# Sliding-window scores: low-part key tile widened to two zero-padded planes in a new SBUF location, with its clearing and synchronisation

A Trainium2 kernel in raw Bass, reviewed for correctness before it was run.

## The reference

~~~python
import math
import jax, jax.numpy as jnp
from jax import lax
import numpy as np
D_MODEL = 1024
BATCH = 1
SEQ = 512
DEPTH = 1
HEAD_DIM = 64
FOX_HEADS = 8
SWA_Q_HEADS = 8
SWA_KV_HEADS = 2
SWA_GROUP = SWA_Q_HEADS // SWA_KV_HEADS
WINDOW = 128
Q_BLOCK = 128
ROPE_THETA = 10000.0
D_FF = -(-8 * D_MODEL // (3 * 256)) * 256
DEEPNORM_ALPHA = (2 * DEPTH) ** 0.25
DEEPNORM_BETA = (8 * DEPTH) ** -0.25
LN_EPS = 1e-5
FOX_W = FOX_HEADS * HEAD_DIM
SWA_QW = SWA_Q_HEADS * HEAD_DIM
SWA_KVW = SWA_KV_HEADS * HEAD_DIM
IN_COLS = 3 * FOX_W + FOX_HEADS + SWA_QW + 2 * SWA_KVW + 2 * D_MODEL
kernel_name = "fox_swa_sink_gated_hybrid_deepnorm"
def layer_norm(x, g, b):
    xf = x.astype(jnp.float32)
    mu = jnp.mean(xf, axis=-1, keepdims=True)
    var = jnp.mean(jnp.square(xf - mu), axis=-1, keepdims=True)
    y = (xf - mu) * lax.rsqrt(var + LN_EPS)
    return (y * g.astype(jnp.float32) + b.astype(jnp.float32)).astype(x.dtype)
def apply_rope(x, pos):
    half = x.shape[-1] // 2
    inv_freq = ROPE_THETA ** (-jnp.arange(0, half, dtype=jnp.float32) / half)
    ang = pos[:, None] * inv_freq[None, :]
    cos = jnp.cos(ang)[None, :, None, :]
    sin = jnp.sin(ang)[None, :, None, :]
    xf = x.astype(jnp.float32)
    x1, x2 = xf[..., :half], xf[..., half:]
    out = jnp.concatenate([x1 * cos - x2 * sin, x2 * cos + x1 * sin], axis=-1)
    return out.astype(x.dtype)
def forgetting_attention(q, k, v, log_f):
    B, S, H, dh = q.shape
    nb = S // Q_BLOCK
    scale = 1.0 / math.sqrt(dh)
    c = jnp.cumsum(log_f, axis=1)
    cT = jnp.transpose(c, (0, 2, 1))
    qb = jnp.transpose(q.reshape(B, nb, Q_BLOCK, H, dh), (1, 0, 2, 3, 4))
    cb = jnp.transpose(c.reshape(B, nb, Q_BLOCK, H), (1, 0, 3, 2))
    kpos = jnp.arange(S)
    def one_block(args):
        qi, ci, i = args
        s = jnp.einsum('bqhd,bkhd->bhqk', qi, k, preferred_element_type=jnp.float32) * scale
        bias = ci[..., :, None] - cT[:, :, None, :]
        qpos = i * Q_BLOCK + jnp.arange(Q_BLOCK)
        mask = kpos[None, :] <= qpos[:, None]
        logits = jnp.where(mask[None, None], s + bias, -jnp.inf)
        p = jax.nn.softmax(logits, axis=-1)
        return jnp.einsum('bhqk,bkhd->bqhd', p.astype(v.dtype), v)
    out = lax.map(one_block, (qb, cb, jnp.arange(nb)))
    return jnp.transpose(out, (1, 0, 2, 3, 4)).reshape(B, S, H, dh)
def sliding_window_sink_attention(q, k, v, sinks):
    B, S, Hq, dh = q.shape
    W = WINDOW
    nb = S // W
    scale = 1.0 / math.sqrt(dh)
    qb = q.reshape(B, nb, W, SWA_KV_HEADS, SWA_GROUP, dh)
    def banded(t):
        tb = t.reshape(B, nb, W, SWA_KV_HEADS, dh)
        prev = jnp.concatenate([jnp.zeros_like(tb[:, :1]), tb[:, :-1]], axis=1)
        return jnp.concatenate([prev, tb], axis=2)
    kk, vv = banded(k), banded(v)
    s = jnp.einsum('bnqhgd,bnkhd->bnhgqk', qb, kk, preferred_element_type=jnp.float32) * scale
    i = jnp.arange(W)[:, None]
    j = jnp.arange(2 * W)[None, :]
    diff = W + i - j
    key_abs = jnp.arange(nb)[:, None, None] * W + j[None] - W
    mask = (diff >= 0)[None] & (diff < WINDOW)[None] & (key_abs >= 0)
    s = jnp.where(mask[None, :, None, None], s, -jnp.inf)
    sink = sinks.astype(jnp.float32).reshape(SWA_KV_HEADS, SWA_GROUP)[None, None, :, :, None, None]
    m = jnp.maximum(jnp.max(s, axis=-1, keepdims=True), sink)
    e = jnp.exp(s - m)
    denom = jnp.sum(e, axis=-1, keepdims=True) + jnp.exp(sink - m)
    p = e / denom
    out = jnp.einsum('bnhgqk,bnkhd->bnqhgd', p.astype(v.dtype), vv)
    return out.reshape(B, S, Hq, dh)
def hybrid_mixer(x, w_in, b_forget, attn_sinks, w_o_fox, w_o_swa, w_out):
    B, S, _ = x.shape
    proj = jnp.einsum('bsd,dc->bsc', x, w_in)
    sizes = [FOX_W, FOX_W, FOX_W, FOX_HEADS, SWA_QW, SWA_KVW, SWA_KVW, D_MODEL, D_MODEL]
    idx = list(np.cumsum(sizes)[:-1])
    q_f, k_f, v_f, f_logit, q_s, k_s, v_s, g_f, g_s = jnp.split(proj, idx, axis=-1)
    log_f = jax.nn.log_sigmoid((f_logit + b_forget).astype(jnp.float32))
    o_f = forgetting_attention(q_f.reshape(B, S, FOX_HEADS, HEAD_DIM),
                               k_f.reshape(B, S, FOX_HEADS, HEAD_DIM),
                               v_f.reshape(B, S, FOX_HEADS, HEAD_DIM), log_f)
    o_f = jnp.einsum('bsc,cd->bsd', o_f.reshape(B, S, FOX_W), w_o_fox)
    pos = jnp.arange(S, dtype=jnp.float32)
    qs = apply_rope(q_s.reshape(B, S, SWA_Q_HEADS, HEAD_DIM), pos)
    ks = apply_rope(k_s.reshape(B, S, SWA_KV_HEADS, HEAD_DIM), pos)
    o_s = sliding_window_sink_attention(qs, ks, v_s.reshape(B, S, SWA_KV_HEADS, HEAD_DIM), attn_sinks)
    o_s = jnp.einsum('bsc,cd->bsd', o_s.reshape(B, S, SWA_QW), w_o_swa)
    merged = jax.nn.sigmoid(g_f) * o_f + jax.nn.sigmoid(g_s) * o_s
    return jnp.einsum('bsd,de->bse', merged, w_out)
def swiglu_ffn(x, w_gate, w_up, w_down):
    h = jax.nn.silu(jnp.einsum('bsd,df->bsf', x, w_gate)) * jnp.einsum('bsd,df->bsf', x, w_up)
    return jnp.einsum('bsf,fd->bsd', h, w_down)
def setup_inputs(seed: int = 0) -> dict:
    key = jax.random.key(seed)
    ks = jax.random.split(key, 16)
    L = DEPTH
    nrm = jax.random.normal
    x = nrm(ks[0], (BATCH, SEQ, D_MODEL), jnp.float32)
    col_scale = jnp.concatenate([
        jnp.ones((2 * FOX_W,), jnp.float32),
        jnp.full((FOX_W,), DEEPNORM_BETA, jnp.float32),
        jnp.ones((FOX_HEADS + SWA_QW + SWA_KVW,), jnp.float32),
        jnp.full((SWA_KVW,), DEEPNORM_BETA, jnp.float32),
        jnp.ones((2 * D_MODEL,), jnp.float32)])
    w_in = nrm(ks[1], (L, D_MODEL, IN_COLS), jnp.float32) * (D_MODEL ** -0.5) * col_scale
    b_forget = 1.0 + 0.1 * nrm(ks[2], (L, FOX_HEADS), jnp.float32)
    attn_sinks = 0.5 * nrm(ks[3], (L, SWA_Q_HEADS), jnp.float32)
    w_o_fox = nrm(ks[4], (L, FOX_W, D_MODEL), jnp.float32) * (FOX_W ** -0.5)
    w_o_swa = nrm(ks[5], (L, SWA_QW, D_MODEL), jnp.float32) * (SWA_QW ** -0.5)
    w_out = nrm(ks[6], (L, D_MODEL, D_MODEL), jnp.float32) * (D_MODEL ** -0.5) * DEEPNORM_BETA
    ln1_g = 1.0 + 0.02 * nrm(ks[7], (L, D_MODEL), jnp.float32)
    ln1_b = 0.02 * nrm(ks[8], (L, D_MODEL), jnp.float32)
    w_gate = nrm(ks[9], (L, D_MODEL, D_FF), jnp.float32) * (D_MODEL ** -0.5)
    w_up = nrm(ks[10], (L, D_MODEL, D_FF), jnp.float32) * (D_MODEL ** -0.5)
    w_down = nrm(ks[11], (L, D_FF, D_MODEL), jnp.float32) * (D_FF ** -0.5) * DEEPNORM_BETA
    ln2_g = 1.0 + 0.02 * nrm(ks[12], (L, D_MODEL), jnp.float32)
    ln2_b = 0.02 * nrm(ks[13], (L, D_MODEL), jnp.float32)
    return {"x": x, "w_in": w_in, "b_forget": b_forget, "attn_sinks": attn_sinks,
            "w_o_fox": w_o_fox, "w_o_swa": w_o_swa, "w_out": w_out,
            "ln1_g": ln1_g, "ln1_b": ln1_b, "w_gate": w_gate, "w_up": w_up,
            "w_down": w_down, "ln2_g": ln2_g, "ln2_b": ln2_b}
def reference(x, w_in, b_forget, attn_sinks, w_o_fox, w_o_swa, w_out,
              ln1_g, ln1_b, w_gate, w_up, w_down, ln2_g, ln2_b):
    h = x
    for l in range(DEPTH):
        mix = hybrid_mixer(h, w_in[l], b_forget[l], attn_sinks[l], w_o_fox[l], w_o_swa[l], w_out[l])
        h = layer_norm(DEEPNORM_ALPHA * h + mix, ln1_g[l], ln1_b[l])
        ff = swiglu_ffn(h, w_gate[l], w_up[l], w_down[l])
        h = layer_norm(DEEPNORM_ALPHA * h + ff, ln2_g[l], ln2_b[l])
    return h
_drawn_inputs = setup_inputs
def setup_inputs(seed=0):
    import zlib
    import numpy as np
    out = dict(_drawn_inputs(seed))
    spreads = {}
    factors = {'b_forget': 64.0,
     'attn_sinks': 31.676,
     'ln1_g': 2.756,
     'ln1_b': 2.87,
     'ln2_g': 8.362,
     'ln2_b': 7.942}
    for name, (base, spread) in spreads.items():
        noise = np.random.default_rng([zlib.crc32(name.encode()), seed]).standard_normal(out[name].shape)
        drawn = base * np.exp(spread * noise) if base else spread * noise
        out[name] = __import__('jax').numpy.asarray(drawn.astype(out[name].dtype))
    for name, factor in factors.items():
        out[name] = (out[name] * factor).astype(out[name].dtype)
    return out
~~~

## The kernel before

This version passed the check below.

Parts that the change does not touch are left out, as marked.

~~~python
from contextlib import ExitStack
import numpy as np
import concourse.bass as bass
from concourse import mybir
ALU = mybir.AluOpType
ACT = mybir.ActivationFunctionType
F32 = mybir.dt.float32
F32R = mybir.dt.float32r
BF16 = mybir.dt.bfloat16
AX_X = mybir.AxisListType.X
P = 128
SEQ = 512
D = 1024
D_FF = 2816
HD = 64
HEADS = 8
FOX_W = HEADS * HD
KV_W = 2 * HD
ALPHA = 2.0 ** 0.25
LN_EPS = 1e-5
SCALE = 1.0 / HD ** 0.5
NEG = -1.0e30
TB = SEQ // P
KC = D // P
FT = D_FF // P
N_QS = (0, 1, 4, 5)
N_VK = (2, 3)
N_QF = 6
N_KF = 10
N_V = 14
N_G = 18
N_WO = 34
N_WOUT = 42
N_FF = 50
N_DN = N_FF + 2 * FT
SLABS = N_DN + FT
VK_W = 2 * KV_W + HEADS
FIRST = 4
RAW = 2
SPL = 4
AHEAD = SPL - 1
LATE = (N_FF, N_FF + 1, N_FF + 2)
PART = (slice(0, D // 2), slice(D // 2, D))
POOL_LO = (*range(10, 17), *range(N_FF, N_FF + 3))
WOUT_TAIL = 4
DN_TAIL = 4
UNITS = 16
N_CUM = 16
LAST_LN = 2 * TB - 1
WARM_UP = 9
ROPE_BANKS = (7, 0, 6, 5)
VK_BANKS = slice(1, 5)
K_BANK = 7
C_BANK = 0
V_BANKS = (2, 3, 4, 7)
O_BANK = 1
WOUT_BANKS = ((6, 7), (0, 1), (2, 3), (4, 5))
DN_BANKS = ((2, 3), (4, 5), (6, 7), (0, 1))
FF_BANKS = ((6, 7), (0, 1))
def unit_step(a):
    return 6 + a if a < 8 else 19 + a - 8
def units_at(n, stage):
    return [a for a in range(UNITS) if unit_step(a) + stage == n]
def proj_bank(n):
    if n in N_QS:
        return ROPE_BANKS[N_QS.index(n)]
    if n < N_V:
        return 0 if n % 2 else 7
    return {27: 2, 28: 3, 30: 1, 32: 1}.get(n, 0)
def score_regions(a):
# ... lines 71 to 77 left out
def pt_parts(a):
    return [(5, 512), (6, 384)] if a < 8 else [(5, 512), (6, 512), (7, 256)]
def probT_parts_before(a):
    return sum(len(pt_parts(b)) for b in range(a))
def half(g):
    return slice(g * HD, (g + 1) * HD)
def bias_rows(g):
    return slice((1 - g) * HD, (1 - g) * HD + 32)
def zero_rows(g):
    return slice((1 - g) * HD + 32, (1 - g) * HD + HD)
def unit_place(a):
    u = a % 8
    return u // 2, u % 2
def program(nc, xT, x, slabs, vk_slabs, rope, rope_tok, sel, b_forget, sinks, ln1_g, ln1_b, ln2_g, ln2_b, out):
    ctx = ExitStack()
    with ctx:
        base = -(-nc.sbuf_base // 64) * 64
        def at(name, kb, shape, dt=F32):
            return nc.alloc_sbuf_tensor_at(name, shape, dt, offset=base + int(kb * 1024))
        def sem(name):
            return ctx.enter_context(nc.semaphore(name))
        xh = at("xh", 0, [P, KC, SEQ], F32R)
        xl = at("xl", 16, [P, KC, SEQ], F32R)
        mh = at("mh", 0, [P, KC, SEQ], F32R)
        ml = at("ml", 16, [P, KC, SEQ], F32R)
        ah = at("ah", 0, [P, SPL, SEQ], F32R)
        al = at("al", 8, [P, SPL, SEQ], F32R)
        sg = at("sg", 16, [P, 2, SEQ])
        ln2p = at("ln2p", 20, [P, 2, D])
        x_raw = at("x_raw", 32, [P, KC, SEQ])
        q_s = at("q_s", 32, [P, HEADS, SEQ], F32R)
        kh_s = at("kh_s", 48, [P, 2, SEQ], F32R)
        kl_s = at("kl_s", 52, [P, SEQ], F32R)
        v_s = at("v_s", 54, [P, TB, 2, 2 * HD], F32R)
        rope1 = [at("rope1_even", 58, [P, SEQ]), at("rope1_odd", 134, [P, SEQ])]
        rope2 = at("rope2", 60, [P, SEQ])
        rope3 = at("rope3", 62, [P, SEQ])
        gates = at("gates", 32, [P, KC, 2, SEQ])
        hTh = at("hTh", 32, [P, KC, SEQ], F32R)
        hTl = at("hTl", 48, [P, KC, SEQ], F32R)
        q_aug = at("q_aug", 56, [P, 2, SEQ], F32R)
        k_aug = at("k_aug", 60, [P, 2, SEQ], F32R)
        kh_f = at("kh_f", 64, [P, HEADS, SEQ], F32R)
        kl_f = at("kl_f", 80, [P, 4, SEQ], F32R)
        q_f = at("q_f", 88, [P, HEADS, SEQ], F32R)
        v_f = at("v_f", 104, [P, TB, HEADS, 2 * HD], F32R)
        o_f = at("o_f", 88, [P, 4, 2, SEQ], F32R)
        o_s = at("o_s", 120, [P, 4, 2, SEQ], F32R)
        res = at("res", 64, [P, TB, D])
        ln1p = at("ln1p", 80, [P, 2, D])
        ffT = at("ffT", 88, [P, FT, SEQ])
        first_raw = at("first_raw", 104, [P, FIRST, KC // 2 * VK_W])
        k_rot = at("k_rot", 136, [P, TB, 2, 2, HD // 2])
        k_sin = at("k_sin", 138, [P, TB, 2, 2, HD // 2])
        cs_tok = at("cs_tok", 140, [P, TB, 2, HD // 2])
        prob = at("prob", 136, [P, 1280])
        pth = at("pth", 141, [P, 1280], F32R)
        ptl = at("ptl", 146, [P, 1280], F32R)
        mt1 = at("mt1", 136, [P, SEQ])
        mt2 = at("mt2", 138, [P, SEQ])
        mg = at("mg", 140, [P, 2, SEQ])
        late_raw = at("late_raw", 136, [P, len(LATE), D])
        raw = at("raw", 151, [P, RAW * D])
# ... lines 141 to 167 left out
        ps = ctx.enter_context(nc.psum_tensor("ps", [P, 8, 512], F32))
# ... lines 169 to 181 left out
        x_hi = sem("x_hi")
        x_lo = sem("x_lo")
        hi_ready = sem("hi_ready")
        lo_ready = sem("lo_ready")
        slab_done = sem("slab_done")
        rope_rot = sem("rope_rot")
        rope_cos = sem("rope_cos")
        rope_sin = sem("rope_sin")
        rope_sum = sem("rope_sum")
        rope_hi = sem("rope_hi")
        rope_done = sem("rope_done")
        k_part = sem("k_part")
        k_rotated = sem("k_rotated")
        kT_done = sem("kT_done")
        kT_hi = sem("kT_hi")
        ks_taken = sem("ks_taken")
        vs_hi = sem("vs_hi")
        vs_taken = sem("vs_taken")
        qk_hi = sem("qk_hi")
        qk_taken = sem("qk_taken")
        v_hi = sem("v_hi")
        v_taken = sem("v_taken")
        gate_taken = sem("gate_taken")
        fg_dve = sem("fg_dve")
        fg_act = sem("fg_act")
        cum_done = sem("cum_done")
        stackT_done = sem("stackT_done")
        bias_ready = sem("bias_ready")
        bias_l_ready = sem("bias_l_ready")
        zeros_made = sem("zeros_made")
        aug_ready = sem("aug_ready")
        scores_done = sem("scores_done")
        max_part = sem("max_part")
        max_done = sem("max_done")
        exp_done = sem("exp_done")
        den_part = sem("den_part")
        rden_done = sem("rden_done")
        norm_done = sem("norm_done")
        probT_done = sem("probT_done")
        probT_hi = sem("probT_hi")
        probT_taken = sem("probT_taken")
        pv_done = sem("pv_done")
        o_low_done = sem("o_low_done")
        o_sum_done = sem("o_sum_done")
        o_hi = sem("o_hi")
        o_lo = sem("o_lo")
        gate_sig = sem("gate_sig")
        merge_part = sem("merge_part")
        merge_taken = sem("merge_taken")
        merge_sum = sem("merge_sum")
        merge_hi = sem("merge_hi")
        merge_lo = sem("merge_lo")
        block_done = sem("block_done")
        ln_part = sem("ln_part")
        ln_var = sem("ln_var")
        ln_root = sem("ln_root")
        ln_rec = sem("ln_rec")
        ln_newton = sem("ln_newton")
        ln_rstd = sem("ln_rstd")
        ln_centred = sem("ln_centred")
        ln_scaled = sem("ln_scaled")
# ... lines 243 to 255 left out
        def slot_start(n):
            return 2 * D + KC // 2 * VK_W if n == N_VK[1] else n % SPL * D
        def raw_of(n):
            if n < FIRST:
# ... lines 260 to 266 left out
        def width_of(n):
            return KC // 2 * VK_W if n in N_VK else D
        block = ctx.enter_context(nc.Block())
        @block.sync
        def _(sp):
            def load(n):
                if n < FIRST:
                    src = vk_slabs[n - N_VK[0]]
                    sp.dma_start(first_raw[:, n, 0:width_of(n)], src).then_inc(first_landed[n], 16)
                else:
                    sp.dma_start(raw[:, (n % RAW) * D:(n % RAW + 1) * D], slabs[n - 2])\
                        .then_inc(slab_landed[n % RAW], 16)
# ... lines 279 to 289 left out
            def load_ring(first, end):
                with sp.Fori(0, (end - first) // RAW) as i:
                    for r in range(RAW):
                        n = first + r
                        sp.wait_ge(lo_ready, i * RAW + (n - RAW + 1))
                        sp.dma_start(raw[:, (n % RAW) * D:(n % RAW + 1) * D],
                                     slabs[bass.ds(i * RAW + (n - 2), 1)].rearrange("a p n -> (a p) n"))\
# ... lines 297 to 299 left out
            for n in LATE:
                sp.dma_start(late_raw[:, n - LATE[0], :], slabs[n - 2]).then_inc(late_landed[n - LATE[0]], 16)
            n = LATE[-1] + 1
            sp.wait_ge(lo_ready, LATE[0])
            sp.dma_start(raw[:, (n % RAW) * D:(n % RAW + 1) * D], slabs[n - 2]).then_inc(slab_landed[n % RAW], 16)
            load_ring(n + 1, SLABS)
            for t in range(TB):
                for q in range(2):
                    sp.wait_ge((ln_left, ln_right)[q], TB + t + 1)
                    cols = slice(512 * q, 512 * q + 512)
                    sp.dma_start(out[t * P:(t + 1) * P, cols], res[:, t, cols]).then_inc(out_landed, 16)
            sp.wait_ge(out_landed, 16 * 2 * TB)
        @block.gpsimd
        def _(pool):
            pool.memset(ident[:, :], 0.0).then_inc(consts_made, 1)
            pool.memset(ones[:, :], 1.0).then_inc(consts_made, 1)
            pool.memset(mask_b[:, :], 0.0).then_inc(consts_made, 1)
            pool.memset(stack[:, :, :], 1.0).then_inc(consts_made, 1)
            pool.wait_ge(consts_made, 4)
            pool.affine_select(out=ident[:, :], in_=ident[:, :], compare_op=ALU.not_equal, fill=1.0,
                               base=0, pattern=[[-1, P]], channel_multiplier=1).then_inc(consts_made, 1)
            pool.affine_select(out=tri[:, :], in_=ones[:, :], compare_op=ALU.is_ge, fill=0.0,
                               base=0, pattern=[[1, P]], channel_multiplier=-1).then_inc(consts_made, 1)
            pool.affine_select(out=mask_b[:, 0:P], in_=mask_b[:, 0:P], compare_op=ALU.is_gt, fill=NEG,
                               base=0, pattern=[[1, P]], channel_multiplier=-1).then_inc(consts_made, 1)
            pool.affine_select(out=mask_b[:, P:2 * P], in_=mask_b[:, P:2 * P], compare_op=ALU.is_ge, fill=NEG,
                               base=0, pattern=[[-1, P]], channel_multiplier=1).then_inc(consts_made, 1)
            pool.wait_ge(consts_made, 8)
            pool.tensor_copy(ident_b[:, :], ident[:, :]).then_inc(consts_made, 1)
            pool.memset(eps_sb[:, :], LN_EPS).then_inc(consts_made, 1)
            pool.wait_ge(x_landed[KC - 1], 16)
            pool.dma_start(sel_sb[:, :], sel).then_inc(small_landed, 16)
            pool.dma_start(bf_sb[:, :], b_forget.partition_broadcast(P)).then_inc(small_landed, 16)
            pool.dma_start(sink_sb[:, :], sinks.partition_broadcast(P)).then_inc(small_landed, 16)
            for k in range(len(N_QS)):
                pool.wait_ge(rope_rot, k + 1)
                if k == 0:
                    pool.wait_ge(cs_landed, 16)
                else:
                    pool.wait_ge(rope_sum, k)
                pool.tensor_tensor(rope3[:, :], rope2[:, :], cs[:, 1, :], ALU.mult).then_inc(rope_sin, 1)
            def slab_lo(n):
                pool.wait_ge(hi_ready, n + 1)
                pool.wait_ge(lo_ready, n)
                pool.tensor_tensor(slot(sl, n), raw_of(n), slot(sh, n).bitcast(F32), ALU.subtract)\
                    .then_inc(lo_ready, 1)
            for n in POOL_LO:
                if n < N_FF:
                    slab_lo(n)
            pool.wait_ge(pv_done, UNITS)
            pool.dma_start(res[:, :, :], x.rearrange("(t p) d -> p t d", p=P)).then_inc(res_landed, 16)
            pool.dma_start(ln1p[:, 0, :], ln1_g.partition_broadcast(P)).then_inc(res_landed, 16)
            pool.dma_start(ln1p[:, 1, :], ln1_b.partition_broadcast(P)).then_inc(res_landed, 16)
            def reciprocal_root(k):
                v, _, r, y = (rstd[:, k % 2, q:q + 1] for q in range(4))
                pool.wait_ge(ln_var, k + 1)
                if k >= 2:
                    pool.wait_ge(ln_left, k - 1)
                pool.tensor_scalar(v, mv[:, k % 2, 1:2], LN_EPS, -0.5, ALU.add, ALU.mult).then_inc(ln_newton, 1)
                pool.wait_ge(ln_rec, k + 1)
                pool.wait_ge(ln_newton, 2 * k + 1)
# ... lines 361 to 388 left out
        def _(act):
            def slab_hi(n):
                if n < FIRST:
                    act.wait_ge(first_landed[n], 16)
                elif n in LATE:
                    act.wait_ge(late_landed[n - LATE[0]], 16)
                    act.wait_ge(slab_done, n - SPL + 1)
                else:
                    act.wait_ge(slab_landed[n % RAW], landed_count(n))
                    act.wait_ge(slab_done, n - SPL + 1)
                act.activation(slot(sh, n, width_of(n)), raw_of(n), ACT.Copy).then_inc(hi_ready, 1)
            def rope_rotate(n, k):
# ... lines 401 to 403 left out
                if k:
                    act.wait_ge(rope_sin, k)
                else:
                    act.wait_ge(x_lo, KC)
                for q in range(4):
# ... lines 409 to 411 left out
            def rope_split(n, k):
                act.wait_ge(rope_sum, k + 1)
                for g in range(2):
                    last = act.activation(q_s[half(g), 2 * k + g, :], rope1[k % 2][half(g), :], ACT.Copy)
                last.then_inc(rope_hi, 1)
            def keys_hi():
                act.wait_ge(kT_done, 1)
                for g in range(2):
                    for dst in range(2):
                        last = act.activation(kh_s[half(dst), g, :], ps[half(g), K_BANK, :], ACT.Copy)
                last.then_inc(kT_hi, 1)
            def take(n):
# ... lines 424 to 430 left out
                elif N_QF <= n < N_KF:
                    act.wait_ge(slab_done, n + 1)
                    for g in range(2):
                        last = act.activation(q_f[half(g), 2 * (n - N_QF) + g, :], ps[half(g), b, :], ACT.Copy,
                                              scale=SCALE)
                    last.then_inc(qk_hi, 1)
                elif N_KF <= n < N_V:
                    act.wait_ge(slab_done, n + 1)
                    for g in range(2):
                        for dst in range(2):
                            last = act.activation(kh_f[half(dst), 2 * (n - N_KF) + g, :], ps[half(g), b, :], ACT.Copy)
                    last.then_inc(qk_hi, 1)
                elif n == N_G - 1:
# ... lines 444 to 466 left out
            def augment(a):
# ... lines 468 to 472 left out
                if a >= 10:
                    act.wait_ge(scores_done, a - 1)
                act.activation(q_aug[half(g), g, :], q_f[half(g), a - 8, :].bitcast(F32), ACT.Copy)
                act.activation(k_aug[half(g), g, :], kl_f[half(g), j, :].bitcast(F32), ACT.Copy).then_inc(aug_ready, 1)
            def take_probT(a):
                act.wait_ge(probT_done, a + 1)
# ... lines 479 to 482 left out
            def take_o_low(a):
                j, g = unit_place(a)
                act.wait_ge(pv_done, a + 1)
                if a >= 1:
                    act.wait_ge(o_sum_done, a)
                act.activation(o_low[half(g), :], ps[half(1), O_BANK, :], ACT.Copy).then_inc(o_low_done, 1)
            def take_o(a):
                j, g = unit_place(a)
                act.wait_ge(o_sum_done, a + 1)
                act.activation((o_s if a < 8 else o_f)[half(g), j, 0, :], o_sum[half(g), :], ACT.Copy)\
                    .then_inc(o_hi, 1)
            def rstd_root(k):
# ... lines 495 to 509 left out
            def part_of_slab_hi(n, q):
                act.wait_ge(part_landed[2 * n + q], 16)
                act.activation(slot(sh, n)[:, PART[q]], raw_of(n)[:, PART[q]], ACT.Copy)\
                    .then_inc(hi_ready if q else part_hi, 1)
            for c in range(KC):
                act.wait_ge(x_landed[c], 16)
# ... lines 516 to 624 left out
        def _(dve):
            def slab_lo(n):
                dve.wait_ge(hi_ready, n + 1)
                if n - 1 in POOL_LO:
                    dve.wait_ge(lo_ready, n)
                w = width_of(n)
                dve.tensor_tensor(slot(sl, n, w), raw_of(n), slot(sh, n, w).bitcast(F32),
                                  ALU.subtract).then_inc(lo_ready, 1)
            def low(dst, src, hi):
                return dve.tensor_tensor(dst, src, hi.bitcast(F32), ALU.subtract)
            def rope_cosine(n, k):
# ... lines 636 to 639 left out
                    dve.wait_ge(rope_done, k - 1)
                dve.scalar_tensor_tensor(out=rope1[k % 2][:, :], in0=ps[:, proj_bank(n), :],
                                         scalar=SCALE, in1=cs[:, 0, :],
                                         op0=ALU.mult, op1=ALU.mult).then_inc(rope_cos, 1)
            def rope_add(k):
                dve.wait_ge(rope_sin, k + 1)
                dve.wait_ge(rope_cos, k + 1)
                dve.tensor_tensor(rope1[k % 2][:, :], rope1[k % 2][:, :], rope3[:, :], ALU.add).then_inc(rope_sum, 1)
            def rope_low(n, k):
                dve.wait_ge(rope_sum, k + 1)
                dve.wait_ge(rope_hi, k + 1)
                for g in range(2):
                    h = 2 * k + g
                    last = low(q_s[half(1 - g), h, :], rope1[k % 2][half(g), :], q_s[half(g), h, :])
                last.then_inc(rope_done, 1)
            def rotate_keys():
                dve.wait_ge(cs_tok_landed, 16)
                k = ps[:, VK_BANKS, KV_W:2 * KV_W].rearrange("p t (g h d) -> p t g h d", g=2, h=2)
                cos, sin = (cs_tok[:, :, w, :].unsqueeze(2).broadcast_to([P, TB, 2, HD // 2]) for w in range(2))
                for h in range(2):
                    dve.tensor_tensor(k_rot[:, :, :, h, :], k[:, :, :, h, :], cos, ALU.mult)
                for h in range(2):
                    dve.tensor_tensor(k_sin[:, :, :, h, :], k[:, :, :, 1 - h, :], sin, ALU.mult).then_inc(k_part, 1)
                dve.wait_ge(k_part, 2)
                for h in range(2):
                    dve.tensor_tensor(k_rot[:, :, :, h, :], k_rot[:, :, :, h, :], k_sin[:, :, :, h, :],
                                      ALU.add if h else ALU.subtract).then_inc(k_rotated, 1)
            def keys_low():
                dve.wait_ge(kT_hi, 1)
                for g in range(2):
                    last = low(kl_s[half(g), :], ps[half(g), K_BANK, :], kh_s[half(g), g, :])
                last.then_inc(ks_taken, 1)
            def take(n):
                b = proj_bank(n)
                if n == N_VK[1]:
                    dve.wait_ge(vs_hi, 1)
                    low(v_s[:, :, :, HD:2 * HD], ps[:, VK_BANKS, 0:KV_W].rearrange("p t (g d) -> p t g d", g=2),
                        v_s[:, :, :, 0:HD]).then_inc(vs_taken, 1)
                elif N_QF <= n < N_KF:
                    dve.wait_ge(qk_hi, n - N_QF + 1)
                    for g in range(2):
                        h = 2 * (n - N_QF) + g
                        last = dve.scalar_tensor_tensor(
                            out=q_f[half(1 - g), h, :], in0=ps[half(g), b, :], scalar=SCALE,
                            in1=q_f[half(g), h, :].bitcast(F32), op0=ALU.mult, op1=ALU.subtract)
                    last.then_inc(qk_taken, 1)
                elif N_KF <= n < N_V:
                    dve.wait_ge(qk_hi, n - N_QF + 1)
                    for g in range(2):
                        last = low(kl_f[half(g), n - N_KF, :], ps[half(g), b, :], kh_f[half(g), 2 * (n - N_KF) + g, :])
                    last.then_inc(qk_taken, 1)
                elif n == N_G - 1:
                    for t in range(TB):
                        dve.wait_ge(v_hi, t + 1)
                        low(v_f[:, t, :, HD:2 * HD], ps[:, V_BANKS[t], :].rearrange("p (h d) -> p h d", d=HD),
                            v_f[:, t, :, 0:HD]).then_inc(v_taken, 1)
            fgn = [0]
            def fg_step(ins):
                fgn[0] += 1
                ins.then_inc(fg_dve, 1)
                dve.wait_ge(fg_dve, fgn[0])
# ... lines 701 to 737 left out
            def take_stacks():
                dve.wait_ge(stackT_done, 1)
                dve.wait_ge(pv_done, 8)
                for t in (q_aug, k_aug):
                    for g in range(2):
                        dve.memset(t[zero_rows(g), g, :].bitcast(F32), 0.0).then_inc(zeros_made, 1)
                for g in range(2):
                    dve.tensor_copy(k_aug[bias_rows(g), g, :], ps[0:32, C_BANK, :]).then_inc(bias_ready, 1)
                dve.tensor_copy(bias_l32[:, :], ps[32:64, C_BANK, :]).then_inc(bias_ready, 1)
            def head_bias(h):
                dve.wait_ge(bias_ready, 3)
                if h >= 2:
                    dve.wait_ge(scores_done, 8 + h - 1)
                dve.tensor_scalar(q_aug[bias_rows(h % 2), h % 2, :], bias_l32[:, :], sel_sb[:, h:h + 1], None, ALU.mult)\
                    .then_inc(bias_l_ready, 1)
            def maxima(a):
# ... lines 754 to 758 left out
                for i, (bank, col, w, _, _) in enumerate(score_regions(a)):
                    s = ps[:, bank, col:col + w]
                    if a < 8:
                        dve.tensor_reduce(smax[:, b, i:i + 1], s, AX_X, ALU.max).then_inc(max_part, 1)
                    else:
                        last = dve.tensor_reduce(nmax[:, b, i:i + 1], s, AX_X, ALU.max, negate=True)
                if a < 8:
# ... lines 766 to 782 left out
            def take_probT(a):
                for k, (bank, w) in enumerate(pt_parts(a)):
                    dve.wait_ge(probT_hi, probT_parts_before(a) + k + 1)
                    last = low(ptl[:, 512 * k:512 * k + w], ps[:, bank, 0:w], pth[:, 512 * k:512 * k + w])
                last.then_inc(probT_taken, 1)
            def sum_o(a):
                j, g = unit_place(a)
                dve.wait_ge(o_low_done, a + 1)
                if a >= 1:
                    dve.wait_ge(o_lo, a)
                dve.tensor_tensor(o_sum[half(g), :], ps[half(0), O_BANK, :], o_low[half(g), :], ALU.add)\
                    .then_inc(o_sum_done, 1)
            def take_o(a):
                j, g = unit_place(a)
                dst = o_s if a < 8 else o_f
                dve.wait_ge(o_hi, a + 1)
                dve.wait_ge(o_sum_done, a + 1)
                low(dst[half(g), j, 1, :], o_sum[half(g), :], dst[half(g), j, 0, :]).then_inc(o_lo, 1)
            def merge(m):
                b = 2 + 2 * (m % 2)
# ... lines 803 to 824 left out
            def residual(k, q):
# ... lines 826 to 833 left out
                if k == TB - 1:
                    dve.wait_ge(slab_done, N_FF)
                else:
                    dve.wait_ge(block_done, 2 * (k - (k >= TB)) + q + 1)
                r = res[:, t, columns(q)]
# ... lines 839 to 843 left out
            def centre(k, after):
# ... lines 845 to 849 left out
                dve.wait_ge(ln_var, k + 1)
                cuts = (0, 256, 512, D) if k == LAST_LN else (0, 512, D)
                for i, (lo, hi) in enumerate(zip(cuts, cuts[1:])):
                    r = res[:, k % TB, lo:hi]
                    ins = dve.scalar_tensor_tensor(out=r, in0=r, scalar=mv[:, s, 0:1], in1=gamma[:, 0, lo:hi],
                                                   op0=ALU.subtract, op1=ALU.mult)
                    if hi == D:
                        ins.then_inc(ln_centred, 1)
                    else:
                        left = signal(ins)
                    if i == 0:
# ... lines 861 to 863 left out
            def scale(k, left):
                beta = (ln1p, ln2p)[k // TB]
                dve.wait_ge(ln_part, left)
                dve.wait_ge(ln_rstd, k + 1)
                for q in range(2 if k == LAST_LN else 1):
                    if q:
                        dve.wait_ge(ln_centred, k + 1)
                    r = res[:, k % TB, columns(q)]
                    dve.scalar_tensor_tensor(out=r, in0=r, scalar=rstd[:, k % 2, 3:4], in1=beta[:, 1, columns(q)],
                                             op0=ALU.mult, op1=ALU.add).then_inc(ln_right if q else ln_left, 1)
            def layer_norm(k):
                first, second = residual(k, 0), residual(k, 1)
# ... lines 876 to 886 left out
            def h_lo(t):
                tok = slice(t * P, (t + 1) * P)
                for q in range(2):
                    dve.wait_ge(hT_hi, 2 * t + q + 1)
                    src = ps[:, WOUT_BANKS[t][q], :].rearrange("p (c q) -> p c q", c=4)
                    last = low(hTl[:, 4 * q:4 * q + 4, tok], src, hTh[:, 4 * q:4 * q + 4, tok])
                last.then_inc(hT_ready, 1)
            def part_of_slab_lo(n, q):
                dve.wait_ge(hi_ready if q else part_hi, n + 1)
                low(slot(sl, n)[:, PART[q]], raw_of(n)[:, PART[q]], slot(sh, n)[:, PART[q]])\
                    .then_inc(lo_ready if q else part_lo, 1)
            for c in range(KC):
                dve.wait_ge(x_hi, c + 1)
# ... lines 900 to 970 left out
            for k in range(2):
                dve.wait_ge(a_hi, k + 1)
                low(al[:, k, :], ffT[:, k, :], ah[:, k, :]).then_inc(a_lo, 1)
            with dve.Fori(1, FT // 2) as i:
                for r in range(4):
# ... lines 976 to 983 left out
                    dve.wait_ge(hi_ready, i * 4 + (m + 1))
                    low(slot(sl, m), raw_of(m), slot(sh, m)).then_inc(lo_ready, 1)
            def down_step(i, r, slab, split):
                m = N_DN + r + AHEAD + 1
                if split:
                    dve.wait_ge(a_hi, i * 4 + (r + 3))
                    s = (r + 2) % SPL
                    low(al[:, s:s + 1, :], ffT[:, bass.ds(i * 4 + (r + 2), 1), :], ah[:, s:s + 1, :])\
                        .then_inc(a_lo, 1)
                if slab:
                    dve.wait_ge(hi_ready, i * 4 + (m + 1))
                    low(slot(sl, m), raw_of(m), slot(sh, m)).then_inc(lo_ready, 1)
            with dve.Fori(0, 4) as i:
                for r in range(4):
                    down_step(i, r, True, True)
            down_step(4, 0, True, True)
            down_step(4, 1, False, True)
            down_step(4, 2, False, True)
            down_step(4, 1, True, False)
            down_step(4, 3, False, True)
            layer_norm(TB)
            layer_norm(TB + 1)
            last_two()
        @block.tensor
        def _(pe):
            def mm3(dst, lh, ll, rh, rl, start, stop):
                pe.matmul(dst, lh, rh, start=start, stop=False)
                pe.matmul(dst, ll, rh, start=False, stop=False)
                return pe.matmul(dst, lh, rl, start=False, stop=stop)
            def cut(n, a, b):
                s = slot_start(n)
                return sh[:, s + a:s + b], sl[:, s + a:s + b]
            def scores(a):
                u = a % 8
                j, g = unit_place(a)
                regions = score_regions(a)
                q, kh = (q_s[:, u, :], kh_s[:, g, :]) if a < 8 else (q_f[:, u, :], kh_f[:, u, :])
                qh, kl = (q[half(g), :], kl_s[half(g), :]) if a < 8 else (q_aug[:, g, :], k_aug[:, g, :])
                if a == 0:
                    pe.wait_ge(vs_taken, 1)
                    pe.wait_ge(ks_taken, 1)
                    pe.wait_ge(consts_made, 9)
                elif a == 8:
                    pe.wait_ge(v_taken, TB)
                    pe.wait_ge(qk_taken, 8)
                else:
                    pe.wait_ge(exp_done, a)
                if a < 8:
                    pe.wait_ge(rope_done, 1 + j)
                else:
                    pe.wait_ge(bias_l_ready, u + 1)
                    pe.wait_ge(aug_ready, u + 1)
                seen = set()
                for i, (bank, col, w, k0, _) in enumerate(regions):
                    pe.matmul(ps[:, bank, col:col + w], q[:, i * P:(i + 1) * P], kh[:, k0 * P:k0 * P + w],
                              start=bank not in seen, stop=False, skip_group_check=True)
                    seen.add(bank)
                for i, (bank, col, w, k0, _) in enumerate(regions):
                    pe.matmul(ps[:, bank, col:col + w], qh[:, i * P:(i + 1) * P], kl[:, k0 * P:k0 * P + w],
                              start=False, stop=False, skip_group_check=True)
                for i, (bank, col, w, _, _) in enumerate(regions):
                    mw = min(w, 2 * P) if a < 8 else P
                    last = pe.matmul(ps[:, bank, col + w - mw:col + w], ident_b[:, :], mask_b[:, 2 * P - mw:2 * P],
                                     start=False, stop=True, skip_group_check=True)
                last.then_inc(scores_done, 1)
            def turn_keys():
                pe.wait_ge(k_rotated, 2)
                pe.wait_ge(rope_rot, 1)
                pe.wait_ge(consts_made, 9)
                for t in range(TB):
                    last = pe.transpose(ps[:, K_BANK, t * P:(t + 1) * P],
                                        k_rot[:, t, :, :, :].rearrange("p g h d -> p (g h d)"), ident[:, :])
                last.then_inc(kT_done, 1)
# ... lines 1057 to 1070 left out
            def values(a):
# ... lines 1072 to 1075 left out
                for kb, (col, w) in enumerate(key_regions(a)):
                    v = v_s[:, kb, g, :] if a < 8 else v_f[:, kb, a - 8, :]
                    for part in (pth, ptl):
                        last = pe.matmul(ps[:, O_BANK, kb * P:kb * P + w], v, part[:, col:col + w],
# ... lines 1080 to 1119 left out
            def slab(n, between):
                if n >= 2:
                    pe.wait_ge(lo_ready, n + 1)
                bank_free(n)
                b = proj_bank(n)
# ... lines 1125 to 1141 left out
                elif n < N_WO:
                    for c in range(KC):
                        if n < 2 and c == 0:
                            pe.wait_ge(part_lo, n + 1)
                        if n < 2 and c == KC // 2:
                            pe.wait_ge(lo_ready, n + 1)
                        if n == 0:
                            pe.wait_ge(x_lo, c + 1)
                        if c == 2:
                            between()
                        last = mm3(ps[:, b, :], *cut(n, c * P, (c + 1) * P), xh[:, c, :], xl[:, c, :],
                                   start=(c == 0), stop=(c == KC - 1))
                else:
                    pe.wait_ge(o_lo, UNITS)
                    b = 2 + 2 * (n % 2)
                    for c in range(8):
                        o = o_f[:, c, :, :] if c < 4 else o_s[:, c - 4, :, :]
                        last = mm3(ps[:, b + c // 4, :], *cut(n, c * P, (c + 1) * P), o[:, 0, :], o[:, 1, :],
                                   start=(c % 4 == 0), stop=(c % 4 == 3))
# ... lines 1161 to 1201 left out
            for c in range(KC - WOUT_TAIL):
                n = N_WOUT + c
                pe.wait_ge(lo_ready, n + 1)
                pe.wait_ge(merge_lo, c + 1)
                for t in range(TB):
# ... lines 1207 to 1220 left out
            def wait_wout(c):
                pe.wait_ge(lo_ready, N_WOUT + c + 1)
                pe.wait_ge(merge_lo, c + 1)
            def between_wout(t, c):
# ... lines 1225 to 1236 left out
            for r in range(4):
                pe.wait_ge(lo_ready, N_FF + r + 1)
                ff_slab(N_FF + r, r // 2, r % 2, slice(0, 2 * P), False)
                if r == 0:
# ... lines 1241 to 1246 left out
            with pe.Fori(1, FT // 2) as i:
                for r in range(4):
                    n = N_FF + r
                    pe.wait_ge(lo_ready, i * 4 + (n + 1))
                    if r % 2 == 0:
                        pe.wait_ge(ff_done, i * 2 + (r // 2 - 1))
# ... lines 1253 to 1256 left out
            def down(i, r, peel):
                n = N_DN + r
                pe.wait_ge(lo_ready, i * 4 + (n + 1))
                pe.wait_ge(a_lo, i * 4 + (r + 1))
                for t in range(TB):
# ... lines 1262 to 1273 left out
            def wait_down(c):
                pe.wait_ge(lo_ready, N_DN + c + 1)
                pe.wait_ge(a_lo, c + 1)
            by_blocks(N_DN, FT - DN_TAIL, DN_TAIL, hidden, DN_BANKS, wait_down, lambda t, c: None, False)
def rope_table():
    half = HD // 2
    freq = (np.float32(10000.0) ** (-np.arange(half, dtype=np.float32) / np.float32(half))).astype(np.float32)
    ang = (np.arange(SEQ, dtype=np.float32)[None, :] * freq[:, None]).astype(np.float32)
    cos, sin = np.cos(ang).astype(np.float32), np.sin(ang).astype(np.float32)
# ... lines 1283 to 1309 left out
def kernel(**inputs):
# ... lines 1311 to 1330 left out
    args = [nc.dram_tensor(f"in_{k}", v.shape, mybir.dt.from_np(v.dtype), kind="ExternalInput").ap()
            for k, v in arrays.items()]
    out = nc.dram_tensor("out_0", (SEQ, D), F32, kind="ExternalOutput").ap()
# ... lines 1334 to 1337 left out
~~~

## The change

The correction matmul of the sliding-window scores (high query times low key) used only 64 partitions of the query tile. The change gives each KV head its own 128-partition plane of low keys, with zeros opposite the half that holds the low query. The whole block `q_s[:, u, :]` can then be the stationary operand in both score matmuls. The larger tile goes where the first weight slab was staged, and GpSimd clears the unused halves once that slab has been split. A new semaphore, `key_zeros`, tells TensorE that the zeros are in place.

~~~diff
--- before.py
+++ after.py
@@ -106,9 +106,9 @@
         ln2p = at("ln2p", 20, [P, 2, D])
         x_raw = at("x_raw", 32, [P, KC, SEQ])
         q_s = at("q_s", 32, [P, HEADS, SEQ], F32R)
         kh_s = at("kh_s", 48, [P, 2, SEQ], F32R)
-        kl_s = at("kl_s", 52, [P, SEQ], F32R)
+        kl_s = at("kl_s", 104, [P, 2, SEQ], F32R)
         v_s = at("v_s", 54, [P, TB, 2, 2 * HD], F32R)
         rope1 = [at("rope1_even", 58, [P, SEQ]), at("rope1_odd", 134, [P, SEQ])]
         rope2 = at("rope2", 60, [P, SEQ])
         rope3 = at("rope3", 62, [P, SEQ])
@@ -208,8 +208,9 @@
         stackT_done = sem("stackT_done")
         bias_ready = sem("bias_ready")
         bias_l_ready = sem("bias_l_ready")
         zeros_made = sem("zeros_made")
+        key_zeros = sem("key_zeros")
         aug_ready = sem("aug_ready")
         scores_done = sem("scores_done")
         max_part = sem("max_part")
         max_done = sem("max_done")
@@ -326,8 +327,11 @@
                                base=0, pattern=[[-1, P]], channel_multiplier=1).then_inc(consts_made, 1)
             pool.wait_ge(consts_made, 8)
             pool.tensor_copy(ident_b[:, :], ident[:, :]).then_inc(consts_made, 1)
             pool.memset(eps_sb[:, :], LN_EPS).then_inc(consts_made, 1)
+            pool.wait_ge(lo_ready, 2)
+            for g in range(2):
+                pool.memset(kl_s[half(1 - g), g, :].bitcast(F32), 0.0).then_inc(key_zeros, 1)
             pool.wait_ge(x_landed[KC - 1], 16)
             pool.dma_start(sel_sb[:, :], sel).then_inc(small_landed, 16)
             pool.dma_start(bf_sb[:, :], b_forget.partition_broadcast(P)).then_inc(small_landed, 16)
             pool.dma_start(sink_sb[:, :], sinks.partition_broadcast(P)).then_inc(small_landed, 16)
@@ -666,9 +670,9 @@
                                       ALU.add if h else ALU.subtract).then_inc(k_rotated, 1)
             def keys_low():
                 dve.wait_ge(kT_hi, 1)
                 for g in range(2):
-                    last = low(kl_s[half(g), :], ps[half(g), K_BANK, :], kh_s[half(g), g, :])
+                    last = low(kl_s[half(g), g, :], ps[half(g), K_BANK, :], kh_s[half(g), g, :])
                 last.then_inc(ks_taken, 1)
             def take(n):
                 b = proj_bank(n)
                 if n == N_VK[1]:
@@ -1017,12 +1021,13 @@
                 u = a % 8
                 j, g = unit_place(a)
                 regions = score_regions(a)
                 q, kh = (q_s[:, u, :], kh_s[:, g, :]) if a < 8 else (q_f[:, u, :], kh_f[:, u, :])
-                qh, kl = (q[half(g), :], kl_s[half(g), :]) if a < 8 else (q_aug[:, g, :], k_aug[:, g, :])
+                qh, kl = (q, kl_s[:, g, :]) if a < 8 else (q_aug[:, g, :], k_aug[:, g, :])
                 if a == 0:
                     pe.wait_ge(vs_taken, 1)
                     pe.wait_ge(ks_taken, 1)
+                    pe.wait_ge(key_zeros, 2)
                     pe.wait_ge(consts_made, 9)
                 elif a == 8:
                     pe.wait_ge(v_taken, TB)
                     pe.wait_ge(qk_taken, 8)
~~~

## The check

The check is the build for the chip, then a run in the instruction-level simulator with its race detector on. The run must end, and the outputs must be finite and agree with the reference within bounds. The ways it can end:

A. it passes
B. a data race: two accesses to the same memory (SBUF, PSUM or DRAM) that nothing orders, a PSUM bank conflict among them
C. a semaphore race: a wait that different increments can meet, or an increment or clear that is not ordered with a wait and can change what the wait sees
D. deadlock or hang: instructions wait on each other for ever, whether the build finds the cycle, the simulator stops, or the run times out
E. NaN or inf turns up in an output or on the way
F. wrong values: finite, but they differ from the reference by more than the check allows
G. a read of memory that was never written or still holds another tile's data, or an access out of bounds
H. the build refuses the kernel: no space, an operand or instruction that the hardware rules do not allow, or a check of the builder such as low-precision accumulation
I. the chip stops the program with an error

## The review, before the run

**Address reuse, most exposed.** `kl_s` is now `[P, 2, SEQ]` at 104 KB, which is 4096 bytes per partition, 104 to 108 KB. Two visible tensors with nearby lifetimes share that range.

- `first_raw` also starts at 104 KB with rows of 4·264·4 = 4224 bytes. Slab 0 fills exactly 104–108 KB, and slab 1 starts at 108.125 KB. Only slab 0's staging is overlaid.
- `v_f` starts at 104 KB with 8·128·4 = 4096 bytes per token block, so `v_f[:, 0]` covers exactly the same bytes.
- `q_f` and `o_f` end at 104 KB. `ffT` covers the range only in the feed-forward phase.

**Slab 0 staging against the memset.** ACT reads the staging after `part_landed` and raises `part_hi` or `hi_ready`. DVE waits for those, reads the same bytes and raises `part_lo`, then `lo_ready`. Pool executes `pool.wait_ge(lo_ready, 2)` before its memsets. The first two increments are DVE's slabs 0 and 1, and Pool's own increments begin with slab 10, later in its program. No other increment can meet the wait, and the landed DMA is covered transitively through ACT and DVE.

**Slab 0 staging against `keys_low`.** DVE writes the other halves after `kT_hi`. That follows `kT_done` from TensorE, which had already waited for `lo_ready` on slab 0. DVE's own earlier read is therefore ordered by a semaphore chain.

**Memset against `keys_low`.** The memset writes `(half(1), 0)` and `(half(0), 1)`. DVE writes `(half(0), 0)` and `(half(1), 1)`. The four pieces are disjoint and cover the tile, so no byte is left unwritten.

**Readers.** `scores(0)` waits for `ks_taken` 1 and `key_zeros` 2. Pool gives exactly two increments, one per `g`, and never touches the semaphore again. Units 1 to 7 follow in TensorE order.

**`v_f` over `kl_s`.** This is the place that deserves the least trust, because the ACT branch `elif n == N_G - 1:` is partly left out. `unit_step` puts unit 7's scores at step 13. The value slabs are 14 to 17 and accumulate in `V_BANKS`, so ACT cannot evacuate them before TensorE finishes slab 17. The Trainium skill's TensorE page says matmuls start and complete in program order, so all reads of `kl_s` are over by then. DVE's low half waits for `v_hi`. Pool's zeros are ordered too, through `key_zeros`, TensorE and then the slab signal.

**Deadlock.** Pool now stops for `lo_ready` 2 before its small DMAs and before `rope_sin`. All ten `consts_made` increments come before the stop. Slabs 0 and 1 need only SP's DMAs, ACT and DVE. A cycle would need ACT or DVE to wait for Pool work behind the stop, such as `rope_sin`, before slab 1's split. With `AHEAD` = 3 and slab 1 handled by the start-up `part_of_slab_lo`, that order is very unlikely.

**Numerics.** `q_s[:, u]` holds high query in `half(g)` and low query in `half(1-g)`. Against `kl_s[:, g]` this gives qh·kl + ql·0, the former product. Both query halves are finite and written before `rope_done`, and the first matmul already reads them all. The K-head index matches `kh_s[:, g, :]`.

**Operands.** The memset through `.bitcast(F32)` on a float32r tile has a precedent in `take_stacks`. Start partitions are 0 and 64. The matmul operands are float32r on 128 partitions, as in the first score loop. Accumulation flags, PSUM banks and regions are unchanged.

**Remaining doubt.** Allocations in the omitted lines could lie in 104–108 KB, but the tensors after `raw` at 151 KB most likely go above it. One extra semaphore counts against the 256 on the core, of which some are reserved.

Chances: A 92%, B 3%, C 1%, D 1%, E 0.5%, F 1%, G 0.5%, H 1%, I 0%.

Forecast: A.

## The result

The version failed with a data race.

~~~text
RaceCondition: Serialization hazard (Pool instruction with Q7 core 4 writing SBUF partitions 64-79 then Pool instruction with Q7 core 0 writing SBUF partitions 64-79): the earlier instruction is Pool instruction #15 and engine Pool is only synchronized with Pool instructions through #13 when the current instruction issues; two Q7 cores both reading, or both writing, the same 16 SBUF partitions at the same time can corrupt data and hang the Pool engine (seen on trn2 hardware). Make the Pool engine wait for the earlier instruction's completion before it issues the current one.
Earlier instruction:
I-236 :  PL Memset out=[dt.float32@eps_sb_117_set:[[1, 128], [1, 1]]] mode=Const constant=925353388  update:S[consts_made]++1
Current instruction:
I-238 :  PL Memset wait:S[lo_ready]>=2 out=[dt.float32@kl_s_60_set+65536:[[1024, 64], [1, 512]]] mode=Const constant=0  update:S[key_zeros]++1
~~~

## The repair

A later version passed the same check. Against the failing version:

~~~diff
--- before.py
+++ after.py
@@ -323,20 +323,19 @@
                                base=0, pattern=[[1, P]], channel_multiplier=-1).then_inc(consts_made, 1)
             pool.affine_select(out=mask_b[:, 0:P], in_=mask_b[:, 0:P], compare_op=ALU.is_gt, fill=NEG,
                                base=0, pattern=[[1, P]], channel_multiplier=-1).then_inc(consts_made, 1)
             pool.affine_select(out=mask_b[:, P:2 * P], in_=mask_b[:, P:2 * P], compare_op=ALU.is_ge, fill=NEG,
                                base=0, pattern=[[-1, P]], channel_multiplier=1).then_inc(consts_made, 1)
             pool.wait_ge(consts_made, 8)
             pool.tensor_copy(ident_b[:, :], ident[:, :]).then_inc(consts_made, 1)
             pool.memset(eps_sb[:, :], LN_EPS).then_inc(consts_made, 1)
             pool.wait_ge(lo_ready, 2)
-            for g in range(2):
-                pool.memset(kl_s[half(1 - g), g, :].bitcast(F32), 0.0).then_inc(key_zeros, 1)
+            pool.memset(kl_s[:, :, :].bitcast(F32), 0.0).then_inc(key_zeros, 1)
             pool.wait_ge(x_landed[KC - 1], 16)
             pool.dma_start(sel_sb[:, :], sel).then_inc(small_landed, 16)
             pool.dma_start(bf_sb[:, :], b_forget.partition_broadcast(P)).then_inc(small_landed, 16)
             pool.dma_start(sink_sb[:, :], sinks.partition_broadcast(P)).then_inc(small_landed, 16)
             for k in range(len(N_QS)):
                 pool.wait_ge(rope_rot, k + 1)
                 if k == 0:
                     pool.wait_ge(cs_landed, 16)
                 else:
@@ -664,18 +663,19 @@
                     dve.tensor_tensor(k_rot[:, :, :, h, :], k[:, :, :, h, :], cos, ALU.mult)
                 for h in range(2):
                     dve.tensor_tensor(k_sin[:, :, :, h, :], k[:, :, :, 1 - h, :], sin, ALU.mult).then_inc(k_part, 1)
                 dve.wait_ge(k_part, 2)
                 for h in range(2):
                     dve.tensor_tensor(k_rot[:, :, :, h, :], k_rot[:, :, :, h, :], k_sin[:, :, :, h, :],
                                       ALU.add if h else ALU.subtract).then_inc(k_rotated, 1)
             def keys_low():
                 dve.wait_ge(kT_hi, 1)
+                dve.wait_ge(key_zeros, 1)
                 for g in range(2):
                     last = low(kl_s[half(g), g, :], ps[half(g), K_BANK, :], kh_s[half(g), g, :])
                 last.then_inc(ks_taken, 1)
             def take(n):
                 b = proj_bank(n)
                 if n == N_VK[1]:
                     dve.wait_ge(vs_hi, 1)
                     low(v_s[:, :, :, HD:2 * HD], ps[:, VK_BANKS, 0:KV_W].rearrange("p t (g d) -> p t g d", g=2),
                         v_s[:, :, :, 0:HD]).then_inc(vs_taken, 1)
@@ -1020,19 +1020,18 @@
             def scores(a):
                 u = a % 8
                 j, g = unit_place(a)
                 regions = score_regions(a)
                 q, kh = (q_s[:, u, :], kh_s[:, g, :]) if a < 8 else (q_f[:, u, :], kh_f[:, u, :])
                 qh, kl = (q, kl_s[:, g, :]) if a < 8 else (q_aug[:, g, :], k_aug[:, g, :])
                 if a == 0:
                     pe.wait_ge(vs_taken, 1)
                     pe.wait_ge(ks_taken, 1)
-                    pe.wait_ge(key_zeros, 2)
                     pe.wait_ge(consts_made, 9)
                 elif a == 8:
                     pe.wait_ge(v_taken, TB)
                     pe.wait_ge(qk_taken, 8)
                 else:
                     pe.wait_ge(exp_done, a)
                 if a < 8:
                     pe.wait_ge(rope_done, 1 + j)
                 else:
~~~

## Which parts matter

Each of these was run through the same check:

- only the part of the repair at lines 332 to 333 (from `for g in range(2):`) of the failing version: deadlocked ("DeadlockException: Deadlock detected! / simulate(): machine quiescent with 19 timeline(s) still parked — deadlock: /   core 0 I-1300: parked on SemWait { wait: SyncWait { sync_type: semaphore, id: 159, ant_name: Some("scores_done"), wait_mode: sem_ge_imm, wait_value: Some(1), wait_reg: None }, receive_overhead_ns: 7 }")
- only the part of the repair at lines 673 to 673 (from `for g in range(2):`) of the failing version: failed with a data race, as before
- only the part of the repair at lines 1029 to 1029 (from `pe.wait_ge(key_zeros, 2)`) of the failing version: failed with a data race, as before
- the repair without its part at lines 332 to 333 (from `for g in range(2):`) of the failing version: failed with a data race, as before
- the repair without its part at lines 673 to 673 (from `for g in range(2):`) of the failing version: passed the check
- the repair without its part at lines 1029 to 1029 (from `pe.wait_ge(key_zeros, 2)`) of the failing version: deadlocked ("DeadlockException: Deadlock detected! / simulate(): machine quiescent with 19 timeline(s) still parked — deadlock: /   core 0 I-1301: parked on SemWait { wait: SyncWait { sync_type: semaphore, id: 159, ant_name: Some("scores_done"), wait_mode: sem_ge_imm, wait_value: Some(1), wait_reg: None }, receive_overhead_ns: 7 }")

## Why

The fault lies in the two new half-height memsets on Pool: `for g in range(2):` with `pool.memset(kl_s[half(1 - g), g, :].bitcast(F32), 0.0)`. For `g` = 0 the output is `half(1)`, partitions 64 to 127. The tool prints it as `kl_s_60_set+65536:[[1024, 64], [1, 512]]`, and 65536 / 1024 is partition 64.

The instruction in front of it is `pool.memset(eps_sb[:, :], LN_EPS)` on 128 partitions. There core 4 writes partitions 64-79. For the new memset the tool names core 0 as the writer of 64-79, so the cores are dealt out from the instruction's first partition. That reading is taken from the message. The hazard concerns partitions, not bytes: `eps_sb` and `kl_s` are different tensors.

Nothing makes Pool wait for the `eps_sb` memset. Pool's last wait on its own work is `pool.wait_ge(consts_made, 8)`, which covers four memsets and four `affine_select`. The `tensor_copy` into `ident_b` is the ninth increment and the `eps_sb` memset the tenth. Taking #15 as the tenth makes #14 the copy and #13 the last `affine_select`, which matches "only synchronized with Pool instructions through #13". The new `pool.wait_ge(lo_ready, 2)` counts DVE's work and says nothing about Pool's.

The repair's one memset, `kl_s[:, :, :]`, starts at partition 0 and spans 128 partitions. Each core then gets the same partitions as in the neighbouring Pool instructions, and no two cores meet. This cures the hazard rather than hiding it. Without this part the race returns; alone, it no longer ends in the race but in a deadlock.

That deadlock is a matter of counts. Pool's single memset comes early in its stream and raises `key_zeros` to 1. TensorE later stands in `scores(0)` at `pe.wait_ge(key_zeros, 2)`, ahead of the matmul that first raises `scores_done`. The printed waiter on `scores_done` 1 therefore never wakes. The TensorE wait for 2 has to go only because the increments fell from two to one. Keeping it while taking the rest of the repair deadlocks; removing it alone leaves the race.

`dve.wait_ge(key_zeros, 1)` has nothing to do with the fault. It guards the new overlap: the full memset now also covers the halves that DVE writes in `keys_low`. The repair passes without it, so something else orders the two. A candidate is `rope_add`, where DVE waits for `rope_sin`, which Pool raises after the memset in program order. Where DVE calls it is left out, so this is not settled. TensorE's zeros are likewise behind `rope_done`, whose chain passes through `rope_sin`.

Keeping the two memsets and adding `pool.wait_ge(consts_made, 10)` in front was not run. It would probably not suffice. Pool's next compute instruction writes `rope3` on all partitions, with core 4 on 64-79 after core 0 wrote there, and before `scores(0)` no engine waits on `key_zeros`.

## On a chip

The tool message says that two Q7 cores writing the same 16 partitions can corrupt data and hang the Pool engine, "seen on trn2 hardware", so the hazard is real and not only the checker's. The Trainium skill's GPSIMD Engine Reference supports the mechanism: consecutive Pool instructions are no barrier between cores. Whether the one-element `eps_sb` memset would still be in flight once `lo_ready` reaches 2 is not shown, and the wait may well make a collision rare.

## The review in hindsight

The review gave B 3% and ordered Pool against DVE, ACT and TensorE, but never Pool against its own previous instruction. The step that stopped short is "Start partitions are 0 and 64." It is true, but it was used only to show that the operands are legal. Left unchecked was the assumption that Pool's stream orders itself.

The deadlock paragraph counted "All ten `consts_made` increments come before the stop" but did not set the ten against `pool.wait_ge(consts_made, 8)`. That difference leaves the `tensor_copy` and the `eps_sb` memset unwaited when a memset starting at partition 64 issues. Both lines are printed in full.

The skill's GPSIMD page says that consecutive Pool instructions do not hold the Q7 cores back. It does not spell out that cores are dealt from the start partition, and its mapping of core k to partitions 16k to 16k+15, read literally, would rule the overlap out; but a change from 128 partitions to a half starting at 64 was reason to look. The place named as least trustworthy, `v_f` over `kl_s`, was not the fault: the repaired kernel keeps that address and passes. The other orderings were not contradicted by any run.

## What to carry to other kernels

When a Pool instruction with a different start partition is placed among full-height ones, find which earlier Pool instructions Pool itself has waited for, and whether later full-height ones wait for it. A wait on another engine's semaphore does not count unless that engine's increment itself came after a wait that covers the Pool instruction, and separate tensors on the same partitions can still collide. Clearing the whole tile from partition 0 keeps the core-to-partition assignment the same; then order that write against anyone who fills part of the tile, and change every wait value when the number of increments changes.
